# Adaptively modulated trunk layer with two gated FFNs, pooling and attention

A Trainium2 kernel in Tile, and a series of changes to it. Each change is traced through the code, then its result is given.

The kernel runs one layer over 256 tokens of width 2048: a gated FFN, a mixing stage of pooling and 16-head attention, and a second gated FFN, each scaled and gated by vectors computed from `c` and `w_ada`. Weight rows stream through `raw` tiles, are split into float32r high and low halves, and are multiplied into two groups of four PSUM banks. The order in which instructions are written comes from a turn counter: `push` queues a matmul step with a lag of `LAG`, `at` attaches side work to a turn, and `hop` puts a bank's product in one turn and its read in the next, stepping past turns listed in `ends`. `ada_plan` uses `spread` to place the modulation rows in turns with spare vector time. Dependencies between tiles in that written order supply the waits, and tagged slots such as `t2`, `raw` and `sg` are reused when an earlier tile's readers have finished.

## The inputs

The reference program's inputs, by name, type and shape:

~~~text
x: float32 [1, 256, 2048]
c: float32 [1, 2048]
w_ada: float32 [1, 2048, 18432]
b_ada: float32 [1, 18432]
g_ffn1: float32 [1, 2048]
w_ffn1_gu: float32 [1, 2048, 11264]
w_ffn1_down: float32 [1, 5632, 2048]
g_mix: float32 [1, 2048]
w_in: float32 [1, 2048, 6400]
pool_mix: float32 [1, 4, 256, 256]
pool_scale: float32 [1, 1024]
w_pool_up: float32 [1, 1024, 2048]
q_gain: float32 [1, 64]
k_gain: float32 [1, 64]
sinks: float32 [1, 16]
rel_bias: float32 [32, 16]
w_attn_up: float32 [1, 1024, 2048]
w_o: float32 [1, 2048, 2048]
g_ffn2: float32 [1, 2048]
w_ffn2_gu: float32 [1, 2048, 11264]
w_ffn2_down: float32 [1, 5632, 2048]
~~~

## The kernel

This version passes the check below. Parts that the changes do not touch are left out, as marked.

~~~python
from collections import deque
from contextlib import ExitStack
import concourse.bass as bass
import concourse.tile as tile
from concourse import mybir
from concourse._compat import with_exitstack
from concourse.masks import make_identity
F32 = mybir.dt.float32
F32R = mybir.dt.float32r
BF16 = mybir.dt.bfloat16
AF = mybir.ActivationFunctionType
ALU = mybir.AluOpType
AX = mybir.AxisListType
P = 128
D = 2048
S = 256
T = S // P
DFF = 5632
KD = D // P
KF = DFF // P
NH, NKV, HD = 16, 2, 64
POOL_WINDOWS = (2, 4, 8, 16)
PW = 1024
GW = 256
EPS = 1e-6
NEG = -1e30
CW = 512
SW = 1024
NB = 32
TOE = 384
RAW = 6
T2 = 3
TA, TB = 5, 4
NS = 7
LAG = 2
ROOM = 2.6
ROWS = 1.3
@with_exitstack
def trunk_layer(ctx, tc, x, c, w_ada, b_ada, g_ffn1, w_ffn1_gu, w_ffn1_down, g_mix, w_in,
                pool_mix, pool_scale, w_pool_up, q_gain, k_gain, sinks, rel_bias, w_attn_up,
                w_o, g_ffn2, w_ffn2_gu, w_ffn2_down, pool_w, onehot, out):
    nc = tc.nc
    pool = lambda name, bufs=1, **kw: ctx.enter_context(tc.tile_pool(name=name, bufs=bufs, **kw))
    const = pool("const")
    sb = pool("sb")
    ps = pool("ps", space=bass.MemoryType.PSUM)
    dram = pool("dram", space=bass.MemoryType.DRAM)
    uid = [0]
    def nm(s):
        uid[0] += 1
        return f"{s}_{uid[0]}"
    def t_(shape, tag, bufs=1, dt=F32):
        return sb.tile(list(shape), dt, tag=tag, bufs=bufs, name=nm(tag))
    cur, rr, held = [0], [0], set()
    def bank_at(i, shape):
        return ps.tile(list(shape), F32, tag=f"bank{i}", name=nm("bank"))
    def bank(shape=(P, CW)):
        for _ in range(4):
            rr[0] = (rr[0] + 1) % 4
            i = (1 - cur[0]) * 4 + rr[0]
            if i not in held:
                return bank_at(i, shape)
        raise RuntimeError("no bank free in the written order")
    ident = const.tile([P, P], F32, name="ident")
    make_identity(nc, ident)
    ones_f = const.tile([P, P], F32, name="ones_f")
    nc.gpsimd.memset(ones_f, 1.0)
    ones = const.tile([P, P], F32R, name="ones")
    nc.vector.tensor_copy(ones, ones_f)
    x_sb = const.tile([P, T, D], F32, name="x_sb")
    KG, KB = 3 * KD + PW // P, 6 * KD
    gcol = const.tile([P, KG], F32, name="gcol")
    bcol = const.tile([P, KB], F32, name="bcol")
    psc = gcol[:, 3 * KD:]
    cs = const.tile([P, KD], F32, name="cs")
    ctx.enter_context(tc.manual_schedule())
    late, plan, pushed, done = deque(), {}, [0], [0]
    def turn_():
        for f in late.popleft():
            f()
        for f in plan.pop(done[0], ()):
            f()
        done[0] += 1
    def push(f):
        late.append([f])
        pushed[0] += 1
        while len(late) > LAG:
            turn_()
    def drain():
        while late:
            turn_()
    def at(n, f, first=False):
        fs = plan.setdefault(max(n, done[0]), [])
        fs.insert(0, f) if first else fs.append(f)
    ends = set()
    def hop(n, f, g, early=False):
        while n in ends or early and n + 1 in ends:
            n += 1
        at(n, f)
        at(n + 1, g)
    def flush():
        drain()
        for n in sorted(plan):
            for f in plan.pop(n):
                f()
    busy, room = {}, {}
    def spread(n, m, cost, cap=9.0):
        out, left = [], 0.0
        while len(out) < m:
            r = room.get(n, ROOM)
            left = min(left, 2 * cost) + max(0.0, min(r - busy.get(n, 0.0), r * cap / ROOM))
            while left >= cost and len(out) < m:
                out.append(n)
                left -= cost
            n += 1
        return out
    def will(n, t):
        busy[n] = busy.get(n, 0.0) + t
    ada_v = w_ada[0].rearrange("(k p) n -> p k n", p=P)
    mcol = const.tile([P, 9, KD], F32, name="mcol")
    gates = {}
    def mod_col(j, b, c0):
        k, n = c0 // P, b.shape[1] // P
        d = t_([P, n, P], "t2", T2)
        nc.vector.tensor_tensor(d, b.rearrange("p (a q) -> p a q", a=n),
                                ident.unsqueeze(1).to_broadcast([P, n, P]), ALU.mult)
        m = mcol[:, j, k:k + n]
        nc.vector.tensor_reduce(m, d, AX.X, ALU.add)
        i, o = j // 3, j % 3
        bc = bcol[:, (2 * i + o) * KD + k:(2 * i + o) * KD + k + n]
        if o == 0:
            nc.vector.tensor_tensor(m, m, bc, ALU.add)
        else:
            nc.vector.scalar_tensor_tensor(out=m, in0=m, scalar=1.0, in1=bc, op0=ALU.add, op1=ALU.add)
            nc.vector.tensor_tensor(m, m, gcol[:, i * KD + k:i * KD + k + n], ALU.mult)
    def ada_plan(js, n0, cap=9.0):
        def sums(j, c0, a, n, o):
            got = []
            def halves():
                hi, lo = t_([P, CW], "t2", T2, F32R), t_([P, CW], "t2", T2, F32R)
                nc.scalar.copy(hi, a[0][:, o:o + CW])
                nc.vector.tensor_tensor(lo, a[0][:, o:o + CW], hi.bitcast(F32), ALU.subtract)
                got.extend((hi, lo))
            def prod():
                got.append(bank())
                nc.tensor.matmul(got[2], ones, got[0], start=True, stop=False)
                nc.tensor.matmul(got[2], ones, got[1], start=False, stop=True)
            def use():
                if j % 3 == 2:
                    if j not in gates:
                        gates[j] = t_([P, D], "gate", 1)
                    nc.scalar.activation(gates[j][:, c0 + o:c0 + o + CW], got[2], AF.Copy, scale=1.0 if j == 5 else 0.5)
                else:
                    mod_col(j, got[2], c0 + o)
            at(n, halves)
            hop(n + 2, prod, use, True)
            will(n, 0.65)
            if j % 3 != 2:
                will(n + 3, 1.7)
        for j, c0, a_w in js:
            a, r, nk = [], [], 2 * SW // a_w
            where = spread(n0, KD, 1.24 * a_w / SW, cap)
            for kk, n in enumerate(where):
                def go(j=j, c0=c0, kk=kk, a=a, r=r, w=a_w, nk=nk):
                    if kk == 0:
                        a.append(t_([P, w], "acc", 2))
                        if j % 3 == 2:
                            nc.gpsimd.memset(a[0], 0.0)
                            nc.gpsimd.dma_start(a[0][0:1, :], b_ada[0:1, j * D + c0:j * D + c0 + w])
                    if kk % nk == 0:
                        r[:] = [t_([P, nk, w], "raw", RAW)]
                        nc.sync.dma_start(r[0], ada_v[:, kk:kk + nk, j * D + c0:j * D + c0 + w])
                    sc = cs[:, kk:kk + 1]
                    if kk == 0 and j % 3 != 2:
                        nc.vector.tensor_scalar_mul(a[0], r[0][:, 0, :], sc)
                    else:
                        nc.vector.scalar_tensor_tensor(out=a[0], in0=r[0][:, kk % nk, :], scalar=sc, in1=a[0],
                                                       op0=ALU.mult, op1=ALU.add)
                at(n, go)
                will(n, 1.24 * a_w / SW)
            n0 = n
            for i in range(a_w // CW):
                sums(j, c0, a, n + 1 + 2 * i, i * CW)
    class Set:
        def __init__(self, w, nk, cols, stat, flip=True, late=False):
            self.w, self.nk, self.stat = w, nk, stat
            c0, cw = self.cols = cols
            self.chunks = [(o, min(CW, cw - o)) for o in range(0, cw, CW)]
            self.flip, self.late, self.banks = flip, late, None
            if not late:
                self.take()
        def take(self):
            if self.flip:
                cur[0] = 1 - cur[0]
            if self.late:
                held.update(range(cur[0] * 4, cur[0] * 4 + 4))
                self.group = cur[0]
            self.banks = [[bank_at(cur[0] * 4 + 2 * t + i, (P, w)) for i, (_, w) in enumerate(self.chunks)]
                          for t in range(T)]
        def load(self, k0, n):
            c0, cw = self.cols
            raw = t_([P, n, cw], "raw", RAW)
            nc.sync.dma_start(raw, self.w[k0 * P:(k0 + n) * P, c0:c0 + cw].rearrange("(k p) n -> p k n", p=P))
            return raw
        def hi_half(self, raw_k):
            wh = t_([P, self.cols[1]], "wh", 3, F32R)
            nc.scalar.copy(wh, raw_k)
            return wh
        def slot(self, where):
            cw = self.cols[1]
            if where == "w":
                return t_([P, cw], "wh", 3, F32R), t_([P, cw], "wl", 3, F32R)
            if isinstance(where, str):
                where = t_([P, 2, cw], where, RAW if where == "raw" else 1, F32R)
            return where[:, 0, :], where[:, 1, :]
        def prep(self, k, raw_k, extra=False, fine=False, given=None):
            c0, cw = self.cols
            if given is not None:
# ... lines 219 to 241 left out
        def free(self, t, i):
            held.discard(self.group * 4 + 2 * t + i)
            return self.banks[t][i]
        def pushes(self, ka, kb, k0=0, k1=None, between=None):
            grp = min(2 * SW // self.cols[1], 4)
            for a in range(ka, kb, grp):
                raw = self.load(a, min(grp, kb - a))
                for k in range(a, min(a + grp, kb)):
                    item = self.prep(k, raw[:, k - a, :])
                    if between is not None and k == ka:
                        between()
                    push(lambda item=item: [self.mm(item, t, None, k0, k1) for t in range(T)])
    ssq = const.tile([P, T, 5], F32, name="ssq")
    nc.gpsimd.memset(ssq, 2 * EPS)
    st = const.tile([P, 8, T], F32, name="st")
    def sumsq(t, n):
        junk = t_([P, CW], "junk", 1, BF16)
        nc.scalar.activation(junk, x_sb[:, t, n * CW:(n + 1) * CW], AF.Square, scale=(D / 2) ** -0.5,
                             accum_out=ssq[:, t, n:n + 1])
    def rsqrt2(v2, s0, r0, a):
        nc.scalar.activation(s0, v2, AF.Sqrt, scale=0.5)
        nc.vector.reciprocal(r0, s0)
        if v2.shape[1] == 1:
            nc.vector.scalar_tensor_tensor(out=a, in0=v2, scalar=r0, in1=r0, op0=ALU.mult, op1=ALU.mult)
        else:
            nc.vector.tensor_tensor(a, r0, r0, ALU.mult)
            nc.vector.tensor_tensor(a, a, v2, ALU.mult)
        nc.vector.tensor_scalar(a, a, -0.25, 1.5, ALU.mult, ALU.add)
    def rstd(t):
        v2, s0, r0, a = (st[:, i, t:t + 1] for i in range(4))
        nc.vector.tensor_reduce(v2, ssq[:, t, :], AX.X, ALU.add)
        rsqrt2(v2, s0, r0, a)
    def scaled(n, t):
        xn = t_([P, CW], "t2", T2)
        nc.vector.tensor_scalar(xn, x_sb[:, t, n * CW:(n + 1) * CW], st[:, 2, t:t + 1], st[:, 3, t:t + 1],
                                ALU.mult, ALU.mult)
        return xn
    def h_T(xn):
        b = bank()
        for f in range(4):
            nc.tensor.transpose(b[:, f * P:(f + 1) * P], xn[:, f * P:(f + 1) * P], ident)
        return b
    def h_mod(b, n, t, jb, hh, hl, direct=False, dve=(0, 2)):
        h = t_([P, 4, P], "t2", T2)
        e = (slice(None), slice(4 * n, 4 * n + 4), slice(t * P, (t + 1) * P))
# ... lines 287 to 303 left out
    def new_h():
        return t_([P, KD, S], "hh", 1, F32R), t_([P, KD, S], "hl", 1, F32R)
    def split_stat(src, kept=None):
        cache, placed = {}, {}
        def halves(hi, lo, k, n):
            nc.scalar.copy(hi, src[:, k:k + n, :])
            nc.vector.tensor_tensor(lo, src[:, k:k + n, :], hi.bitcast(F32), ALU.subtract)
            return hi, lo
# ... lines 312 to 327 left out
    def residual(banks, c0, jgate, after, toks=range(T), chunks=range(2)):
        for t in toks:
            for i in chunks:
                cs_ = slice(c0 + i * CW, c0 + (i + 1) * CW)
                y = t_([P, CW], "t2", T2)
                nc.vector.tensor_tensor(y, banks[t][i], gates[jgate][:, cs_], ALU.mult)
                nc.vector.tensor_tensor(x_sb[:, t, cs_], x_sb[:, t, cs_], y, ALU.add)
                after(t, (c0 + i * CW) // CW)
    def sqrt_table():
        nc.scalar.activation(st[:, 6, 0:1], ssq[:, 1, 1:2], AF.Sqrt)
# ... lines 338 to 352 left out
    def transition(s, c0, jgate, jb, nxt):
# ... lines 354 to 358 left out
        nx = [None] * TB
        def hi(k, where):
            nx[k] = (k, *n.slot(where), n.stat(k))
            nc.scalar.copy(nx[k][1], raw[k // 2][:, k % 2, :])
        def lo(k):
            nc.vector.tensor_tensor(nx[k][2], raw[k // 2][:, k % 2, :], nx[k][1].bitcast(F32), ALU.subtract)
# ... lines 365 to 420 left out
        rest = ((2, 0), (2, 1), (3, 0), (3, 1))
        for q, o in enumerate((0, 1, 3, 5)):
            at(n0 + o, lambda: bs.append(h_T(xs[-1])))
            if q < 3:
                at(n0 + o, lambda q=q: xs.append(scaled(*rest[q + 1])))
            at(n0 + o + 1, lambda q=q: [None for _ in h_mod(bs[q], *rest[q], jb, hh, hl, False, (0,))], True)
            will(n0 + o, 0.55)
            will(n0 + o + 1, 1.1)
        return n, hh, hl
    def turn_T(src, f0, n, actT, at_blocks, at_moves):
        z = []
        def blocks(t):
            if not z:
                z.append(t_([P, T, n], "raw", RAW))
            nc.vector.transpose(z[0][:, t, :], (src() if callable(src) else src)[:, t, 0:n])
        def move(i, j):
            k, m = f0 // P, n // P
            nc.scalar.copy(actT[32 * j:32 * j + 32, k:k + m, :].rearrange("p k (t i r) -> p k t i r", t=T, i=4)[:, :, :, i, :],
                           z[0][32 * i:32 * i + 32].rearrange("p t (k j r) -> p k t j r", j=4, r=32)[:, :, :, j, :])
        for t in range(T):
# ... lines 441 to 443 left out
    def ffn(w_gu, w_down, hh, hl, actT, f0, sg, g, jgate, after, js):
        stat = lambda k: (hh[:, k, :], hl[:, k, :])
        tk = [(t, i) for t in range(T) for i in range(2)]
        def silus(sg, banks):
            for t, i in tk:
                if i * CW < sg.shape[2]:
                    nc.scalar.activation(sg[:, t, i * CW:(i + 1) * CW], banks(t, i), AF.Silu)
        n, first = pushed[0], sg is not None
        if g is not None:
            n -= LAG
        for f in range(f0, DFF, SW):
            u = min(SW, DFF - f) / SW
            for i in range(KD * (1 if first else 2) - (TB if g is not None and f == f0 else 0)):
                room[n], busy[n] = ROOM * u, busy.get(n, 0.0) + 1.18 * u
                n += 1
            ends.update((n - 1, n - 1 - KD))
            first = False
            for i, v in enumerate((1.36, 1.36, 1.22, 1.22)):
                will(n - 1 + i * (2 if f + SW < DFF < f + 2 * SW and i > 1 else 1), v * u)
        ends.update((n + KF - 1, n + 2 * KF - TA - 1))
        for i in range(2 * KF):
            will(n + i, 1.18 + (0.34 if i < KF or not 4 <= i - KF < 4 + KD else 0.0))
        for i in range(4):
            will(n + KF - 1 + 2 * i, 1.36)
        ada_plan(js, pushed[0], ROWS)
        while f0 < DFF:
            fw = min(SW, DFF - f0)
            if sg is None:
                s, g = g or Set(w_gu, KD, (f0, fw), stat, late=True), None
                s.pushes(TB + LAG if s.banks else 0, KD)
                sg = t_([P, T, fw], "sg", 1)
                late[-1].append(lambda s=s, sg=sg: silus(sg, s.free))
            s = Set(w_gu, KD, (DFF + f0, fw), stat, late=True)
            s.pushes(0, KD)
            def times(t, i, s=s, sg=sg):
                a = sg[:, t, i * CW:(i + 1) * CW]
                nc.vector.tensor_tensor(a, s.free(t, i), a, ALU.mult)
            e = pushed[0] - 1
            for q, (t, i) in enumerate((t, i) for t in range(T) for i in range(len(s.chunks))):
                at(e + q // 2, lambda t=t, i=i, times=times: times(t, i), True)
            u = 2 if f0 + fw < DFF < f0 + fw + SW else 1
            turn_T(sg, f0, fw, actT, lambda t: e + u * (2 + t), lambda q: e + u * (5 + q))
            sg = None
            f0 += fw
        kept = (*new_h(), {})
        s = Set(w_down, KF, (0, SW), split_stat(actT, kept), late=True)
        s.pushes(0, KF)
        e = pushed[0] - 1
        for q, (t, i) in enumerate(tk):
            at(e + 2 * q, lambda t=t, i=i, s=s: (s.free(t, i), residual(s.banks, 0, jgate, lambda *a: None, (t,), (i,))), True)
            at(e + 2 * q + 1, lambda t=t, i=i: after(t, i))
        if jgate == 2:
            at(e + 9, sqrt_table)
        s = Set(w_down, KF, (SW, SW), split_stat(actT, kept), late=True)
        s.pushes(0, KF - TA, 0, KF)
        return s
    c_row = t_([KD, P], "t2", T2)
    nc.sync.dma_start(c_row, c[0].rearrange("(k p) -> k p", p=P))
    for t in range(T):
        nc.sync.dma_start(x_sb[:, t, :], x[0, t * P:(t + 1) * P, :])
    grow = t_([KG, P], "sh", 2)
    for i, g in enumerate((g_ffn1, g_mix, g_ffn2, pool_scale)):
        n = g.shape[1] // P
        nc.gpsimd.dma_start(grow[i * KD:i * KD + n, :], g[0].rearrange("(k p) -> k p", p=P))
# ... lines 508 to 511 left out
    rel = const.tile([NB + 1, NH], F32, name="rel")
    nc.gpsimd.memset(rel[NB:NB + 1, :], NEG)
    nc.gpsimd.dma_start(rel[0:NB, :], rel_bias)
    sink = const.tile([P, NH], F32, name="sink")
    nc.gpsimd.dma_start(sink, sinks[0:1, :].to_broadcast([P, NH]))
    gq = const.tile([P, 2], F32, name="gq")
# ... lines 518 to 520 left out
    flip = const.tile([P, P], F32, name="flip")
# ... lines 522 to 524 left out
    def ada_load(c0, w, k0):
        nk = SW // w
        raw = t_([P, nk, 2, w], "raw", RAW)
        for j in (1, 0):
            nc.sync.dma_start(raw[:, :, j, :], ada_v[:, k0:k0 + nk, j * D + c0:j * D + c0 + w])
        return raw
    def ada_acc(acc, r, kk, first):
        sc = cs[:, kk:kk + 1]
        if first:
            nc.vector.tensor_scalar_mul(acc, r, sc)
        else:
            nc.vector.scalar_tensor_tensor(out=acc, in0=r, scalar=sc, in1=acc, op0=ALU.mult, op1=ALU.add)
    def ada_col(k, n, j, sums):
        m = mcol[:, j, k:k + n]
        if j == 0:
            nc.vector.tensor_tensor(m, sums, bcol[:, k:k + n], ALU.add)
        else:
            nc.vector.scalar_tensor_tensor(out=m, in0=sums, scalar=1.0, in1=bcol[:, KD + k:KD + k + n],
                                           op0=ALU.add, op1=ALU.add)
            nc.vector.tensor_tensor(m, m, gcol[:, k:k + n], ALU.mult)
    def x_row(k, m=2):
        xn = t_([P, T, m * P], "t2", T2)
        for t in range(T):
            nc.scalar.activation(xn[:, t, :], x_sb[:, t, k * P:(k + m) * P], AF.Copy, scale=st[:, 4, t:t + 1])
        return xn
    def x_T(xn, b):
        for f in range(xn.shape[2] // P):
            for t in range(T):
                nc.tensor.transpose(b[:, f, t * P:(t + 1) * P], xn[:, t, f * P:(f + 1) * P], ident)
        return b
    def h_pair(b, k, m=2):
        h = t_([P, m, S], "t2", T2)
        for f in range(m):
            nc.scalar.activation(h[:, f, :], b[:, f, :], AF.Identity, scale=mcol[:, 1, k + f:k + f + 1],
                                 bias=mcol[:, 0, k + f:k + f + 1])
        nc.scalar.copy(hh[:, k:k + m, :], h)
        nc.vector.tensor_tensor(hl[:, k:k + m, :], h, hh[:, k:k + m, :].bitcast(F32), ALU.subtract)
# ... lines 562 to 574 left out
    def first_pe(kk, j):
        for a in range(2):
            nc.tensor.matmul(bsum[j][a], braw[kk // 4][:, kk % 4, j, a * P:(a + 1) * P], cs[:, kk:kk + 1],
                             start=kk == 0, stop=False)
    def first_dve(k0):
        for kk in range(k0 + 1, k0 + 4):
            ada_acc(acc0, braw[k0 // 4][:, kk - k0], kk, kk == 1)
# ... lines 582 to 648 left out
        def rows(kk, k=k, n=n, nk=nk, acc=acc, raw=raw):
            if kk == 0:
                acc.append(t_([P, 2, n * P], "acc", 2))
            if kk % nk == 0:
                raw[:] = [ada_load(k * P, n * P, kk)]
            ada_acc(acc[0], raw[0][:, kk % nk], kk, kk == 0)
        def end(k=k, n=n, acc=acc):
            b = bank((P, 2, n))
            for j in (1, 0):
                for a in range(n):
                    nc.tensor.matmul(b[:, j, a:a + 1], acc[0][:, j, a * P:(a + 1) * P], ones_f[:, 0:1],
                                     start=True, stop=True)
            for j in (1, 0):
                ada_col(k, n, j, b[:, j, :])
# ... lines 663 to 683 left out
    for i, k0, k1 in segs:
        s = Set(w_ffn1_gu[0], KD, cols[i], hstat, late=True)
        if n0 == 0:
            raw = t_([P, 2, SW], "raw", RAW)
            for k in range(2):
                nc.sync.dma_start(raw[:, k, :], w_ffn1_gu[0][k * P:(k + 1) * P, cols[i][0]:cols[i][0] + SW])
            h = t_([P, 2, S], "t2", T2)
            s0_ = s.hi_half(raw[:, 0, :])
            for f in range(2):
                nc.scalar.activation(hh[:, f, :], b0[:, f, :], AF.Identity, scale=mcol[:, 1, f:f + 1],
                                     bias=mcol[:, 0, f:f + 1])
                nc.vector.tensor_scalar(h[:, f, :], b0[:, f, :], mcol[:, 1, f:f + 1], mcol[:, 0, f:f + 1],
                                        ALU.mult, ALU.add)
# ... lines 697 to 699 left out
        else:
            s.pushes(k0, k1, k0, k1)
        n0 = pushed[0] - 1
        for q, (t, c_) in enumerate((t, c_) for t in range(T) for c_ in range(2)):
            at(n0 + (q // 2 if k1 > 2 else 0), lambda i=i, k0=k0, k1=k1, s=s, t=t, c_=c_: evac(i, k0, k1, s, t, c_), True)
        if k1 == KD and i in (4, 2, 0):
            turn_T(part[i + 1], i // 2 * SW, SW, actT, lambda t: n0 + 2 + t, lambda q: n0 + 5 + q // 2 * (2 if i else 1))
    toe = dram.tile([NH, TOE], F32, name="toe")
    oh = t_([NB + 1, TOE], "sh", 2)
    nc.gpsimd.dma_start(oh, onehot)
    tb = []
    def toe_prod():
        tb.append(bank((P, TOE)))
        nc.tensor.matmul(tb[0][:NH, :], rel, oh, start=True, stop=True)
    def toe_out():
        rt = t_([NH, TOE], "sl", 2)
        nc.vector.tensor_copy(rt, tb[0][:NH, :])
        nc.gpsimd.dma_start(toe, rt)
        nc.vector.tensor_scalar_mul(gq[:, 0:1], gq[:, 0:1], HD ** -0.5)
    hop(pushed[0] + 8, toe_prod, toe_out)
    s = ffn(w_ffn1_gu[0], w_ffn1_down[0], hh, hl, actT, NS // 2 * SW, part[NS - 1], None, 2, sumsq,
            [(j, c, SW) for j in (2, 4, 3) for c in (0, SW)] + [(7, 0, CW)])
    WI = w_in[0]
    QO, KO, UO, GA, GB = PW, PW + NH * HD, 0, PW + NH * HD + 2 * NKV * HD, PW + NH * HD + 2 * NKV * HD + D
    sQ, hh, hl = transition(s, SW, 2, 3, lambda stat: Set(WI, KD, (QO, PW), stat, flip=False, late=True))
    hstat2 = lambda k: (hh[:, k, :], hl[:, k, :])
    big = t_([P, KF * S], "big", 1)
    def carve(o, *shape):
        n = 1
        for s_ in shape:
            n *= s_
        assert o + n <= KF * S
        a = big[:, o:o + n]
        if len(shape) == 2:
            return a.rearrange("p (a b) -> p a b", b=shape[1])
        return a.rearrange("p (a b c) -> p a b c", b=shape[1], c=shape[2])
    q_sb = carve(0, T, PW)
    mixT = carve(0, 8, S)
    attnT = carve(2048, 8, S)
    u_sb = carve(4096, T, PW)
    kv_sb = carve(6144, T, 256)
    bias = carve(6144, 2, S)
    qT = carve(6656, 8, S)
    kT = carve(8704, NKV, S)
    vR = carve(9216, T, P)
    lg = carve(9472, 4, TOE)
    poolw = carve(9472, 4, TOE)
    sa_ = carve(4096, T, SW)
    mT = carve(6144, KD, S)
    n0 = pushed[0] - LAG
    nQ, nK = n0, n0 + KD - TB
    nU = nK + KD
    G = [nU + KD]
    Y, B, A = [], [], []
    for half_ in range(2):
        Y.append(G[-1] + KD)
        B.append(Y[-1] + 8)
        A.append(B[-1] + KD)
        G.append(A[-1] + 8)
    W0 = G.pop()
    W1 = W0 + KD
    first = [nK, nU, *G, *Y, *B, *A, W0, W1, W1 + KD - TA]
    ends.update(n - 1 for n in first)
    for n in range(nQ, W1 + KD - TA):
        u = 0.26 if nK <= n < nU else 1.0
        room[n] = ROOM * u
        will(n, 1.18 * u)
        if any(a <= n < a + 8 for a in Y + A) or n >= W0:
            will(n, 0.34)
    def do(n, cost, f):
        at(n, f)
        will(n, cost)
    NQK = NH + NKV
    qs = const.tile([P, 6, T, NQK], F32, name="qs")
    def qk_sums(t, o, src, h0, nh):
        w = nh * HD
        sq = t_([P, w], "t2", T2)
        nc.vector.tensor_tensor(sq, src[:, t, o:o + w], src[:, t, o:o + w], ALU.mult)
        nc.vector.tensor_reduce(qs[:, 0, t, h0:h0 + nh], sq.rearrange("p (h d) -> p h d", d=HD), AX.X, ALU.add)
    def qk_root():
        nc.vector.tensor_scalar(qs[:, 1], qs[:, 0], 2.0 / HD, 2 * EPS, ALU.mult, ALU.add)
        nc.scalar.activation(qs[:, 2], qs[:, 1], AF.Sqrt, scale=0.5)
    def qk_rsqrt():
        r0, a = qs[:, 3], qs[:, 4]
        nc.vector.reciprocal(r0, qs[:, 2])
        nc.vector.tensor_tensor(a, r0, r0, ALU.mult)
        nc.vector.tensor_tensor(a, a, qs[:, 1], ALU.mult)
        nc.vector.tensor_scalar(a, a, -0.25, 1.5, ALU.mult, ALU.add)
        nc.vector.tensor_tensor(qs[:, 5], r0, a, ALU.mult)
    def qk_scale(t):
        q3 = q_sb[:, t, :].rearrange("p (h d) -> p h d", d=HD)
        nc.vector.tensor_tensor(q3, q3, qs[:, 5, t, 0:NH].unsqueeze(2).to_broadcast([P, NH, HD]), ALU.mult)
        k3 = kv_sb[:, t, 0:P].rearrange("p (h d) -> p h d", d=HD)
        nc.vector.tensor_tensor(k3, k3, qs[:, 5, t, NH:NQK].unsqueeze(2).to_broadcast([P, NKV, HD]), ALU.mult)
    def with_bank(n, shape, f, g, early=False):
        b = []
        hop(n, lambda: (b.append(bank(shape)), f(b[0])), lambda: g(b[0]), early)
    def pair_T(n, src, f0, dst):
        def f(b):
            for a in range(2):
                for t in range(T):
                    nc.tensor.transpose(b[:, (2 * a + t) * P:(2 * a + t + 1) * P], src(t, f0 + a), ident)
        with_bank(n, (P, CW), f, lambda b: dst(f0, b))
    for t in range(T):
        do(nU + 1 + 2 * t, 1.4, lambda t=t: qk_sums(t, 0, q_sb, 0, 8))
        do(nU + 2 + 2 * t, 1.4, lambda t=t: qk_sums(t, CW, q_sb, 8, 8))
        do(nU + 5, 0.4, lambda t=t: qk_sums(t, 0, kv_sb, NH, NKV))
    do(nU + 5, 0.2, qk_root)
    do(nU + 6, 0.9, qk_rsqrt)
    for t in range(T):
        do(nU + 7 + t, 1.4, lambda t=t: qk_scale(t))
    def q_dst(f0, b):
        nc.scalar.activation(qT[:, f0:f0 + 2, :].rearrange("p a b -> p (a b)"), b, AF.Copy, scale=gq[:, 0:1])
    for a in range(0, 8, 2):
        pair_T(nU + 10 + a // 4, lambda t, f: q_sb[:, t, f * P:(f + 1) * P], a, q_dst)
    kds = t_([P, NKV, T, 2, HD], "sl", 2)
    def k_twice():
        for kv in range(NKV):
            for t in range(T):
                for r in range(2):
                    nc.vector.tensor_copy(kds[:, kv, t, r, :], kv_sb[:, t, kv * HD:(kv + 1) * HD])
    def k_turn(b):
        for kv in range(NKV):
            for t in range(T):
                o = kv * S + (T - 1 - t) * P
                nc.tensor.matmul(b[:, o:o + P], kds[:, kv, t].rearrange("p a b -> p (a b)"), flip, start=True, stop=True)
    def v_turn(b):
        for t in range(T):
            nc.tensor.matmul(b[:, t * P:(t + 1) * P], flip, kv_sb[:, t, P:2 * P], start=True, stop=True)
    do(nU + 9, 0.9, k_twice)
    with_bank(nU + 12, (P, CW), k_turn,
              lambda b: nc.scalar.activation(kT.rearrange("p a b -> p (a b)"), b, AF.Copy, scale=gq[:, 1:2]))
    with_bank(nU + 13, (P, S), v_turn, lambda b: nc.scalar.copy(vR.rearrange("p a b -> p (a b)"), b))
    pT_ = []
    def pool_prod(a):
        def f(b):
            if not pT_:
                pT_.append(t_([P, 8, S], "sg", 1))
            g = a // 2
            for f_ in range(2):
                lhs = lambda t: u_sb[:, t, (a + f_) * P:(a + f_ + 1) * P]
                nc.tensor.matmul(b[:, f_, :], lhs(0), poolw[:, g, 0:S], start=True, stop=False)
                nc.tensor.matmul(b[:, f_, P:S], lhs(1), poolw[:, g, S:TOE], start=False, stop=True)
        return f
    pm = []
    def pm_load():
        pm.append(t_([P, 8, GW], "raw", RAW))
        nc.sync.dma_start(pm[0], pool_mix[0].rearrange("g (k p) d -> p (g k) d", p=P))
    def mix_prod(a):
        def f(b):
            g, dd = a // 2, a % 2
            for k in range(2):
                nc.tensor.matmul(b, pm[0][:, 2 * g + k, dd * P:(dd + 1) * P], pT_[0][:, 2 * g + k, :],
                                 start=k == 0, stop=k == 1)
        return f
    at(nQ + 4, lambda: nc.sync.dma_start(poolw, pool_w.rearrange("g p n -> p g n")))
    at(G[0], pm_load)
    for a in range(0, 8, 2):
        with_bank(G[0] + 1 + a // 4, (P, 2, S), pool_prod(a),
                  lambda b, a=a: nc.vector.tensor_copy(pT_[0][:, a:a + 2, :], b))
        will(G[0] + 2 + a // 4, 0.7)
    for a in range(8):
        with_bank(G[0] + 4 + a // 2, (P, S), mix_prod(a),
                  lambda b, a=a: nc.scalar.activation(mixT[:, a, :], b, AF.Copy, scale=psc[:, a:a + 1]))
    am = const.tile([P, 2, 6, 2, 2], F32, name="am")
    spans = ((0, S), (S, TOE))
    pT = []
    def heads(n, g):
        h0, kv, l = 2 * g, g // 4, lg[:, 2 * (g % 2):2 * (g % 2) + 2, :]
        m, ng, sm, es, rc, dn = (am[:, g % 2, i] for i in range(6))
        snk = sink[:, h0:h0 + 2]
        def logits(i):
            def f(b):
                r = slice(i * HD, (i + 1) * HD)
                nc.tensor.matmul(b[:, 0:S], qT[r, g, P:2 * P], kT[r, kv, :], start=True, stop=True)
                nc.tensor.matmul(b[:, S:TOE], qT[r, g, 0:P], kT[r, kv, P:2 * P], start=True, stop=True)
            return f
        def add(i):
            def f(b):
                nc.vector.tensor_tensor(l[:, i, 0:S], b[:, 0:S], bias[:, i, :], ALU.add)
                nc.vector.tensor_tensor(l[:, i, S:TOE], b[:, S:TOE], bias[:, i, 0:P], ALU.add)
            return f
        def top():
            for blk, (a, e) in enumerate(spans):
                nc.vector.tensor_reduce(m[:, blk, :], l[:, :, a:e], AX.X, ALU.max)
                nc.vector.tensor_tensor(m[:, blk, :], m[:, blk, :], snk, ALU.max)
                nc.vector.tensor_tensor(es[:, blk, :], snk, m[:, blk, :], ALU.subtract)
            nc.vector.tensor_scalar_mul(ng, m, -1.0)
        def exps():
            nc.scalar.activation(es, es, AF.Exp)
            for i in range(2):
                for blk, (a, e) in enumerate(spans):
                    nc.scalar.activation(l[:, i, a:e], l[:, i, a:e], AF.Exp, bias=ng[:, blk, i:i + 1],
                                         accum_out=sm[:, blk, i:i + 1])
        def over():
            nc.vector.tensor_tensor(dn, sm, es, ALU.add)
            nc.vector.reciprocal(rc, dn)
        def parts():
            for blk, (a, e) in enumerate(spans):
                nc.scalar.mul(l[:, 0, a:e], l[:, 0, a:e], rc[:, blk, 0:1])
                nc.vector.tensor_scalar_mul(l[:, 1, a:e], l[:, 1, a:e], rc[:, blk, 1:2])
        def turn(i):
            def f(b):
                for c_ in range(3):
                    nc.tensor.transpose(b[:, c_ * P:(c_ + 1) * P], l[:, i, c_ * P:(c_ + 1) * P], ident)
            return f
        def turned(i):
            def f(b):
                if g % 2 == i == 0:
                    pT[:] = [t_([P, 3, 4, P], "sg", 1)]
                nc.scalar.copy(pT[0][:, :, 2 * (g % 2) + i, :], b.rearrange("p (g q) -> p g q", g=3))
            return f
        at(n - 1, lambda: nc.gpsimd.dma_start(bias, bass.AP(tensor=toe[:].tensor, offset=toe[:].offset + h0 * TOE,
                                                          ap=[[1, P], [TOE, 2], [1, S]])))
        for i in range(2):
            with_bank(n, (P, TOE), logits(i), add(i))
        will(n + 1, 1.4)
        do(n + 2, 1.5, top)
        at(n + 3, exps)
        do(n + 4, 0.3, over)
        do(n + 5, 0.5, parts)
        for i in range(2):
            with_bank(n + 6, (P, TOE), turn(i), turned(i))
        if g % 2 == 0:
            return
        def out_prod(blk):
            def f(b):
                for hf in range(2):
                    r = slice(hf * HD, (hf + 1) * HD)
                    vs = slice(kv * HD, (kv + 1) * HD)
                    if blk:
                        nc.tensor.matmul(b[r], vR[:, 1, vs], pT[0][:, 0, hf::2, :], start=True, stop=False)
                        nc.tensor.matmul(b[r], vR[:, 0, vs], pT[0][:, 1, hf::2, :], start=False, stop=True)
                    else:
                        nc.tensor.matmul(b[r], vR[:, 0, vs], pT[0][:, 2, hf::2, :], start=True, stop=True)
            return f
        for blk in range(2):
            with_bank(n + 8, (P, 2, P), out_prod(blk),
                      lambda b, blk=blk: nc.vector.tensor_copy(attnT[:, g - 1:g + 1, blk * P:(blk + 1) * P], b), True)
        will(n + 9, 0.8)
    for half_ in range(2):
        for q in range(2):
            will(B[half_] - 1 + q, 1.4)
            if half_ == 0:
                will(A[0] + 11 + q, 1.22)
        for q in range(4):
            will(A[half_] + 7 + q, 1.4)
    for q in range(4):
        will(W1 - 1 + 2 * q, 1.4)
    for g, n in enumerate((3, 7, 10, 14, 17, 21, 25, 28)):
        heads(G[0] + n, g)
    ada_plan([(j, c, SW) for j in (5, 6) for c in (0, SW)] + [(7, CW, CW), (7, SW, SW)], nQ)
    tk = [(t, i) for t in range(T) for i in range(2)]
    def copies(s, dst, e):
        for t in range(T):
            for i, (o, w) in enumerate(s.chunks):
                at(e + t, lambda t=t, i=i, o=o, w=w: nc.scalar.copy(dst[:, t, o:o + w], s.free(t, i)), True)
    sQ.pushes(TB + LAG, KD)
    copies(sQ, q_sb, nK - 1)
    s = Set(WI, KD, (KO, 256), hstat2, late=True)
    s.pushes(0, KD)
    copies(s, kv_sb, nU - 1)
    s = Set(WI, KD, (UO, PW), hstat2, late=True)
    s.pushes(0, KD)
    copies(s, u_sb, G[0] - 1)
    def sig(s, e, dst):
        for q, (t, i) in enumerate(tk):
            at(e + q // 2, lambda t=t, i=i: nc.scalar.activation(dst()[:, t, i * CW:(i + 1) * CW], s.free(t, i), AF.Sigmoid), True)
    for half_ in range(2):
# ... lines 969 to 974 left out
        def pooled(t, i, s=s):
            a = sa_[:, t, i * CW:(i + 1) * CW]
            nc.vector.tensor_tensor(a, s.free(t, i), a, ALU.mult)
        for q, (t, i) in enumerate(tk):
            at(B[half_] - 1 + q // 2, lambda t=t, i=i, f=pooled: f(t, i), True)
        s = Set(WI, KD, (GB + c0, SW), hstat2, late=True)
        s.pushes(0, KD)
        sgb = []
        def sgb_(sgb=sgb):
            if not sgb:
                sgb.append(t_([P, T, SW], "sg", 1))
            return sgb[0]
        sig(s, A[half_] - 1, sgb_)
        s = Set(w_attn_up[0], 8, (c0, SW), split_stat(attnT), late=True)
        s.pushes(0, 8)
        def merged(t, i, s=s, sgb=sgb):
            o = slice(i * CW, (i + 1) * CW)
            a = sgb[0][:, t, o]
            nc.vector.tensor_tensor(a, s.free(t, i), a, ALU.mult)
            nc.vector.tensor_tensor(a, a, sa_[:, t, o], ALU.add)
# ... lines 995 to 1012 left out
    def store(t, n):
        nc.gpsimd.dma_start(ov[:, t, n * CW:(n + 1) * CW], x_sb[:, t, n * CW:(n + 1) * CW])
# ... lines 1015 to 1019 left out
    def end(t, a, e):
        o = slice(SW + a, SW + e)
        y = t_([P, e - a], "t2", T2)
        nc.vector.tensor_tensor(y, s.banks[t][a // CW][:, a % CW:a % CW + e - a], gates[8][:, o], ALU.mult)
        nc.vector.tensor_tensor(x_sb[:, t, o], x_sb[:, t, o], y, ALU.add)
        nc.sync.dma_start(ov[:, t, o], x_sb[:, t, o])
# ... lines 1026 to 1030 left out
_INS = ['x', 'c', 'w_ada', 'b_ada', 'g_ffn1', 'w_ffn1_gu', 'w_ffn1_down', 'g_mix', 'w_in', 'pool_mix',
        'pool_scale', 'w_pool_up', 'q_gain', 'k_gain', 'sinks', 'rel_bias', 'w_attn_up', 'w_o',
        'g_ffn2', 'w_ffn2_gu', 'w_ffn2_down']
_OUTS = [((1, S, D), 'float32')]
# ... lines 1035 to 1054 left out
def kernel(**inputs):
# ... lines 1056 to 1062 left out
    for name in _INS:
        a = _np.ascontiguousarray(inputs[name])
        arrays[f"in_{name}_dram"] = a
        args.append(nc.dram_tensor(f"in_{name}_dram", a.shape, _mybir.dt.from_np(a.dtype), kind="ExternalInput").ap())
    for name, a in zip(("pool_w", "onehot"), _shape_constants()):
        arrays[f"const_{name}_dram"] = a
        args.append(nc.dram_tensor(f"const_{name}_dram", a.shape, _mybir.dt.from_np(a.dtype), kind="ExternalInput").ap())
    for i, (shape, dtype) in enumerate(_OUTS):
        dt = _mybir.dt.from_np(_np.dtype(dtype))
        args.append(nc.dram_tensor(f"out_{i}_dram", shape, dt, kind="ExternalOutput").ap())
# ... lines 1073 to 1077 left out
~~~

## The check

Each version is built for the chip and then run in the instruction-level simulator with its race detector on. The run must end, and the outputs must be finite and agree with the reference within bounds. A version can fail by a data race (a PSUM bank conflict among them), a semaphore race, a deadlock, NaN or inf, wrong values, a read of memory that it has not written, or a refusal by the build. The simulator fills memory that was never written with NaN and refuses most reads of bytes that still belong to an earlier tile. Tile gives a tile its slot at its first write; tiles of one tag take their slots in the order in which the code first writes them, while other ready work may be reordered; a deadlock over slots is found when the kernel is built.

## Change 1, to the kernel above

This one passes the check and is taken as given; a later change starts from it.

~~~diff
--- before.py
+++ after.py
@@ -30,11 +30,11 @@
 TOE = 384
 RAW = 6
 T2 = 3
+TAIL = 4
 TA, TB = 5, 4
 NS = 7
 LAG = 2
 ROOM = 2.6
-ROWS = 1.3
 @with_exitstack
 def trunk_layer(ctx, tc, x, c, w_ada, b_ada, g_ffn1, w_ffn1_gu, w_ffn1_down, g_mix, w_in,
                 pool_mix, pool_scale, w_pool_up, q_gain, k_gain, sinks, rel_bias, w_attn_up,
@@ -104,11 +104,10 @@
             for f in plan.pop(n):
                 f()
     busy, room = {}, {}
-    def spread(n, m, cost, cap=9.0):
+    def spread(n, m, cost):
         out, left = [], 0.0
         while len(out) < m:
-            r = room.get(n, ROOM)
-            left = min(left, 2 * cost) + max(0.0, min(r - busy.get(n, 0.0), r * cap / ROOM))
+            left = min(left, 2 * cost) + max(0.0, room.get(n, ROOM) - busy.get(n, 0.0))
             while left >= cost and len(out) < m:
                 out.append(n)
                 left -= cost
@@ -159,7 +158,7 @@
                 will(n + 3, 1.7)
         for j, c0, a_w in js:
             a, r, nk = [], [], 2 * SW // a_w
-            where = spread(n0, KD, 1.24 * a_w / SW, cap)
+            where = spread(n0, KD, 1.24 * a_w / SW)
             for kk, n in enumerate(where):
                 def go(j=j, c0=c0, kk=kk, a=a, r=r, w=a_w, nk=nk):
                     if kk == 0:
@@ -465,7 +464,7 @@
             will(n + i, 1.18 + (0.34 if i < KF or not 4 <= i - KF < 4 + KD else 0.0))
         for i in range(4):
             will(n + KF - 1 + 2 * i, 1.36)
-        ada_plan(js, pushed[0], ROWS)
+        ada_plan(js, pushed[0])
         while f0 < DFF:
             fw = min(SW, DFF - f0)
             if sg is None:
@@ -718,7 +717,7 @@
         nc.vector.tensor_scalar_mul(gq[:, 0:1], gq[:, 0:1], HD ** -0.5)
     hop(pushed[0] + 8, toe_prod, toe_out)
     s = ffn(w_ffn1_gu[0], w_ffn1_down[0], hh, hl, actT, NS // 2 * SW, part[NS - 1], None, 2, sumsq,
-            [(j, c, SW) for j in (2, 4, 3) for c in (0, SW)] + [(7, 0, CW)])
+            [(j, c, SW) for j in (2, 4, 3) for c in (0, SW)] + [(7, 0, CW), (7, CW, CW)])
     WI = w_in[0]
     QO, KO, UO, GA, GB = PW, PW + NH * HD, 0, PW + NH * HD + 2 * NKV * HD, PW + NH * HD + 2 * NKV * HD + D
     sQ, hh, hl = transition(s, SW, 2, 3, lambda stat: Set(WI, KD, (QO, PW), stat, flip=False, late=True))
@@ -811,7 +810,7 @@
     def q_dst(f0, b):
         nc.scalar.activation(qT[:, f0:f0 + 2, :].rearrange("p a b -> p (a b)"), b, AF.Copy, scale=gq[:, 0:1])
     for a in range(0, 8, 2):
-        pair_T(nU + 10 + a // 4, lambda t, f: q_sb[:, t, f * P:(f + 1) * P], a, q_dst)
+        pair_T(nU + 9 + a // 4, lambda t, f: q_sb[:, t, f * P:(f + 1) * P], a, q_dst)
     kds = t_([P, NKV, T, 2, HD], "sl", 2)
     def k_twice():
         for kv in range(NKV):
@@ -827,9 +826,9 @@
         for t in range(T):
             nc.tensor.matmul(b[:, t * P:(t + 1) * P], flip, kv_sb[:, t, P:2 * P], start=True, stop=True)
     do(nU + 9, 0.9, k_twice)
-    with_bank(nU + 12, (P, CW), k_turn,
+    with_bank(nU + 11, (P, CW), k_turn,
               lambda b: nc.scalar.activation(kT.rearrange("p a b -> p (a b)"), b, AF.Copy, scale=gq[:, 1:2]))
-    with_bank(nU + 13, (P, S), v_turn, lambda b: nc.scalar.copy(vR.rearrange("p a b -> p (a b)"), b))
+    with_bank(nU + 12, (P, S), v_turn, lambda b: nc.scalar.copy(vR.rearrange("p a b -> p (a b)"), b))
     pT_ = []
     def pool_prod(a):
         def f(b):
@@ -894,10 +893,9 @@
         def over():
             nc.vector.tensor_tensor(dn, sm, es, ALU.add)
             nc.vector.reciprocal(rc, dn)
-        def parts():
-            for blk, (a, e) in enumerate(spans):
-                nc.scalar.mul(l[:, 0, a:e], l[:, 0, a:e], rc[:, blk, 0:1])
-                nc.vector.tensor_scalar_mul(l[:, 1, a:e], l[:, 1, a:e], rc[:, blk, 1:2])
+            for i in range(2):
+                for blk, (a, e) in enumerate(spans):
+                    nc.vector.tensor_scalar_mul(l[:, i, a:e], l[:, i, a:e], rc[:, blk, i:i + 1])
         def turn(i):
             def f(b):
                 for c_ in range(3):
@@ -909,17 +907,16 @@
                     pT[:] = [t_([P, 3, 4, P], "sg", 1)]
                 nc.scalar.copy(pT[0][:, :, 2 * (g % 2) + i, :], b.rearrange("p (g q) -> p g q", g=3))
             return f
-        at(n - 1, lambda: nc.gpsimd.dma_start(bias, bass.AP(tensor=toe[:].tensor, offset=toe[:].offset + h0 * TOE,
+        at(n - 1, lambda: nc.sync.dma_start(bias, bass.AP(tensor=toe[:].tensor, offset=toe[:].offset + h0 * TOE,
                                                           ap=[[1, P], [TOE, 2], [1, S]])))
         for i in range(2):
             with_bank(n, (P, TOE), logits(i), add(i))
         will(n + 1, 1.4)
         do(n + 2, 1.5, top)
         at(n + 3, exps)
-        do(n + 4, 0.3, over)
-        do(n + 5, 0.5, parts)
+        do(n + 4, 1.2, over)
         for i in range(2):
-            with_bank(n + 6, (P, TOE), turn(i), turned(i))
+            with_bank(n + 5, (P, TOE), turn(i), turned(i))
         if g % 2 == 0:
             return
         def out_prod(blk):
@@ -934,9 +931,9 @@
                         nc.tensor.matmul(b[r], vR[:, 0, vs], pT[0][:, 2, hf::2, :], start=True, stop=True)
             return f
         for blk in range(2):
-            with_bank(n + 8, (P, 2, P), out_prod(blk),
+            with_bank(n + 7, (P, 2, P), out_prod(blk),
                       lambda b, blk=blk: nc.vector.tensor_copy(attnT[:, g - 1:g + 1, blk * P:(blk + 1) * P], b), True)
-        will(n + 9, 0.8)
+        will(n + 8, 0.8)
     for half_ in range(2):
         for q in range(2):
             will(B[half_] - 1 + q, 1.4)
@@ -948,7 +945,7 @@
         will(W1 - 1 + 2 * q, 1.4)
     for g, n in enumerate((3, 7, 10, 14, 17, 21, 25, 28)):
         heads(G[0] + n, g)
-    ada_plan([(j, c, SW) for j in (5, 6) for c in (0, SW)] + [(7, CW, CW), (7, SW, SW)], nQ)
+    ada_plan([(j, c, SW) for j in (5, 6) for c in (0, SW)] + [(7, SW, SW)], nQ)
     tk = [(t, i) for t in range(T) for i in range(2)]
     def copies(s, dst, e):
         for t in range(T):
~~~

## Change 2, on top of change 1

This one passes the check and is taken as given; some later changes start from it.

~~~diff
--- before.py
+++ after.py
@@ -132,7 +132,7 @@
         else:
             nc.vector.scalar_tensor_tensor(out=m, in0=m, scalar=1.0, in1=bc, op0=ALU.add, op1=ALU.add)
             nc.vector.tensor_tensor(m, m, gcol[:, i * KD + k:i * KD + k + n], ALU.mult)
-    def ada_plan(js, n0, cap=9.0):
+    def ada_plan(js, n0):
         def sums(j, c0, a, n, o):
             got = []
             def halves():
~~~

## Change 3, on top of change 2

~~~diff
--- before.py
+++ after.py
@@ -717,7 +717,7 @@
         nc.vector.tensor_scalar_mul(gq[:, 0:1], gq[:, 0:1], HD ** -0.5)
     hop(pushed[0] + 8, toe_prod, toe_out)
     s = ffn(w_ffn1_gu[0], w_ffn1_down[0], hh, hl, actT, NS // 2 * SW, part[NS - 1], None, 2, sumsq,
-            [(j, c, SW) for j in (2, 4, 3) for c in (0, SW)] + [(7, 0, CW), (7, CW, CW)])
+            [(j, c, SW) for j in (2, 4, 3) for c in (0, SW)] + [(7, 0, CW)])
     WI = w_in[0]
     QO, KO, UO, GA, GB = PW, PW + NH * HD, 0, PW + NH * HD + 2 * NKV * HD, PW + NH * HD + 2 * NKV * HD + D
     sQ, hh, hl = transition(s, SW, 2, 3, lambda stat: Set(WI, KD, (QO, PW), stat, flip=False, late=True))
~~~

The change takes the (7, CW, CW) job out of the list that the first ffn passes to ada_plan. Two things are to be checked: whether the remaining ada_plan jobs together still write every column of mcol[:, 7] before it is read, and whether the re-spread rows still find acc and raw slots in the written order.

A job `(7, c0, a_w)` ends in `mod_col`, which writes `m = mcol[:, j, k:k + n]` with `k` = `c0 // P`. Row 7 has `KD` = 16 columns for the 2048 features. The first ffn's list now stops at `(7, 0, CW)`, which fills columns 0 to 3. The plan that starts at `nQ` carries `(7, SW, SW)`, which fills columns 8 to 15. Columns 4 to 7 belonged to `(7, CW, CW)`, and in the version this starts from the `nQ` list does not hold that job.

For j = 7, `i, o = j // 3, j % 3` gives 2 and 1. With i = 2 the slice of `gcol` is the part filled from `g_ffn2`, so this row is the scale of the second FFN's input, needed for all 2048 features.

On the slots, the removal only withdraws requests: one `acc` tile and four `raw` tiles, since `nk` is 4 for 16 rows. The job stood last, so `spread` leaves the earlier rows of that list in their turns. Nothing there supplies the gap, and modulating features 512 to 1023 reads four columns of `mcol` that were never written.

Verdict: it reads memory that it has not written, or goes out of bounds.

Result: the version read memory that it had not written, or went out of bounds.

~~~text
RuntimeError: Attempt to read data for sbuf tensor mcol_81 (id: 13) accessed memory that's uninitialized
~~~

## Change 4, to the kernel above

~~~diff
--- before.py
+++ after.py
@@ -909,17 +909,16 @@
                     pT[:] = [t_([P, 3, 4, P], "sg", 1)]
                 nc.scalar.copy(pT[0][:, :, 2 * (g % 2) + i, :], b.rearrange("p (g q) -> p g q", g=3))
             return f
-        at(n - 1, lambda: nc.gpsimd.dma_start(bias, bass.AP(tensor=toe[:].tensor, offset=toe[:].offset + h0 * TOE,
+        at(n - 1, lambda: nc.sync.dma_start(bias, bass.AP(tensor=toe[:].tensor, offset=toe[:].offset + h0 * TOE,
                                                           ap=[[1, P], [TOE, 2], [1, S]])))
         for i in range(2):
             with_bank(n, (P, TOE), logits(i), add(i))
         will(n + 1, 1.4)
         do(n + 2, 1.5, top)
         at(n + 3, exps)
-        do(n + 4, 0.3, over)
-        do(n + 5, 0.5, parts)
+        do(n + 4, 1.2, over)
         for i in range(2):
-            with_bank(n + 6, (P, TOE), turn(i), turned(i))
+            with_bank(n + 5, (P, TOE), turn(i), turned(i))
         if g % 2 == 0:
             return
         def out_prod(blk):
~~~

The change issues the bias load from sync, replaces the scheduled over and parts with over at a higher cost, and moves turn one step earlier. Two things are to be checked: whether lg is still multiplied by rc before turn reads it, and whether out_prod of an odd group reads pT before turned of the next even group replaces it.

In this kernel `over` holds only the sum into `dn` and `nc.vector.reciprocal(rc, dn)`. The products with `rc` are in `parts`, and the line that scheduled it, `do(n + 5, 0.5, parts)`, is gone. So `turn` transposes unnormalised exponentials. That fault shows only when outputs are compared; another read is met sooner.

Count turns from `G[0]`. `Y[0]` is 16 and `B[0]` is 24, so `ends` holds 15 and 23. Group 3 starts at 14, and its `out_prod` asks for 22 with `early` set: 22 + 1 is in `ends`, 23 is in `ends`, so `hop` settles on 24. Group 4 starts at 17, and its `turn` asks for 22 without `early`, which is accepted. Its `turned` therefore runs at 23 and replaces `pT[0]` by a new `sg` tile.

At 24 group 3's `out_prod` evaluates `pT[0]` and gets that new tile. Group 4 filled positions 0 and 1; `hf::2` also reads 2 and 3, which group 5's `turned` fills at 27. Those bytes of the one `sg` slot still belong to the earlier tile, and the read is refused. A chip would multiply wrong probabilities.

Verdict: it reads memory that it has not written, or goes out of bounds.

Result: the version read memory that it had not written, or went out of bounds.

~~~text
RuntimeError: Attempt to read data for sbuf tensor sg_1398_7710 (id: 1193) accessed memory that's potentially conflicting with
  - sg_1369_7531 (line 53, id: 1172)
~~~

## Change 5, to the kernel above

~~~diff
--- before.py
+++ after.py
@@ -30,6 +30,7 @@
 TOE = 384
 RAW = 6
 T2 = 3
+TAIL = 4
 TA, TB = 5, 4
 NS = 7
 LAG = 2
@@ -811,7 +812,7 @@
     def q_dst(f0, b):
         nc.scalar.activation(qT[:, f0:f0 + 2, :].rearrange("p a b -> p (a b)"), b, AF.Copy, scale=gq[:, 0:1])
     for a in range(0, 8, 2):
-        pair_T(nU + 10 + a // 4, lambda t, f: q_sb[:, t, f * P:(f + 1) * P], a, q_dst)
+        pair_T(nU + 9 + a // 4, lambda t, f: q_sb[:, t, f * P:(f + 1) * P], a, q_dst)
     kds = t_([P, NKV, T, 2, HD], "sl", 2)
     def k_twice():
         for kv in range(NKV):
@@ -827,9 +828,9 @@
         for t in range(T):
             nc.tensor.matmul(b[:, t * P:(t + 1) * P], flip, kv_sb[:, t, P:2 * P], start=True, stop=True)
     do(nU + 9, 0.9, k_twice)
-    with_bank(nU + 12, (P, CW), k_turn,
+    with_bank(nU + 11, (P, CW), k_turn,
               lambda b: nc.scalar.activation(kT.rearrange("p a b -> p (a b)"), b, AF.Copy, scale=gq[:, 1:2]))
-    with_bank(nU + 13, (P, S), v_turn, lambda b: nc.scalar.copy(vR.rearrange("p a b -> p (a b)"), b))
+    with_bank(nU + 12, (P, S), v_turn, lambda b: nc.scalar.copy(vR.rearrange("p a b -> p (a b)"), b))
     pT_ = []
     def pool_prod(a):
         def f(b):
~~~

The change adds an unused constant TAIL and moves the pair_T, k_turn and v_turn steps one turn earlier. Two things are to be checked: whether both qk_scale calls are written before the first pair_T reads q_sb, and whether k_twice has filled kds before k_turn reads it.

`qk_scale` is placed by `do(nU + 7 + t, 1.4, ...)`, so its two calls run in turns nU + 7 and nU + 8. `pair_T` now takes nU + 9 for a = 0 and 2, and nU + 10 for a = 4 and 6. `do` does not shift a turn that is still ahead and `hop` only raises a turn, so every transpose of `q_sb` is written after both scalings, and the dependency on `q_sb` carries the wait.

`k_twice` stays at nU + 9, while `k_turn` asks for nU + 11, so `kds` is complete before its matmuls are written. `v_turn` at nU + 12 reads `kv_sb`, whose bytes `bias` shares from 6144; the first `bias` load is at `G[0]` + 2, which is nU + 18.

Banks also hold. In turn nU + 10 the two earlier `q_dst` reads stand before the two new products, and in nU + 11 two reads stand before `k_turn`, so these steps leave at most two banks pending. `with_bank` charges nothing to `busy`, so `spread` keeps every modulation row in its turn. `TAIL` only names a number.

Verdict: it passes the check.

Result: the version passed the check.

## Change 6, on top of change 2

~~~diff
--- before.py
+++ after.py
@@ -931,9 +931,9 @@
                         nc.tensor.matmul(b[r], vR[:, 0, vs], pT[0][:, 2, hf::2, :], start=True, stop=True)
             return f
         for blk in range(2):
-            with_bank(n + 7, (P, 2, P), out_prod(blk),
+            with_bank(n + 8, (P, 2, P), out_prod(blk),
                       lambda b, blk=blk: nc.vector.tensor_copy(attnT[:, g - 1:g + 1, blk * P:(blk + 1) * P], b), True)
-        will(n + 8, 0.8)
+        will(n + 9, 0.8)
     for half_ in range(2):
         for q in range(2):
             will(B[half_] - 1 + q, 1.4)
@@ -945,7 +945,7 @@
         will(W1 - 1 + 2 * q, 1.4)
     for g, n in enumerate((3, 7, 10, 14, 17, 21, 25, 28)):
         heads(G[0] + n, g)
-    ada_plan([(j, c, SW) for j in (5, 6) for c in (0, SW)] + [(7, SW, SW)], nQ)
+    ada_plan([(j, c, SW) for j in (5, 6) for c in (0, SW)] + [(7, CW, CW), (7, SW, SW)], nQ)
     tk = [(t, i) for t in range(T) for i in range(2)]
     def copies(s, dst, e):
         for t in range(T):
~~~

The change moves out_prod and its cost one step later and adds the (7, CW, CW) job to the ada_plan that starts at nQ. Two things are to be checked: whether computing mcol[:, 7] for those columns a second time leaves the same values for its readers, and whether out_prod, after hop's shifts, reads pT before turned of the next even group replaces it.

The added job ends in `mod_col` with j = 7 and writes `mcol[:, 7, 4:8]`, as the first ffn's `(7, CW, CW)` does. Each pass first touches `m` with `nc.vector.tensor_reduce(m, d, AX.X, ALU.add)`, which overwrites it, then adds 1 and `bc` and multiplies by the `gcol` slice. The weights, `cs`, `bcol` and `gcol` slices are the same, so the second pass leaves the same four columns. The steps of `heads` have fixed turns, which an extra job does not move.

Count turns from `G[0]`: `Y[0]` is 16 and `B[0]` is 24, so `ends` holds 15 and 23. Group 3 starts at 14. Its `out_prod` now asks for 22 with `early` set; 22 + 1 is in `ends`, then 23 is itself in `ends`, so `hop` gives 24. Group 4 starts at 17; its `turn` at 22 is accepted, and its `turned` at 23 replaces `pT[0]` by a new `sg` tile.

At 24 group 3's `out_prod` reads `pT[0]`, the new tile. `hf::2` covers positions 2 and 3, which group 5's `turned` writes at 27. Those bytes still belong to the earlier `sg` tile, and the read is refused; a chip would use wrong probabilities.

Verdict: it reads memory that it has not written, or goes out of bounds.

Result: the version read memory that it had not written, or went out of bounds.

~~~text
RuntimeError: Attempt to read data for sbuf tensor sg_1407_7767 (id: 1201) accessed memory that's potentially conflicting with
  - sg_1378_7580 (line 53, id: 1180)
~~~
